# A change to a kernel

A Trainium2 kernel in raw Bass. Each change is traced through the code before it is run; then its result is given, and at the end why.

## The inputs

From the reference program:

~~~python
D_MODEL = 1024
BATCH = 1
SEQ = 512
DEPTH = 2
GRID_W = 64
CTX_LEN = 256
N_MIXERS = 2
RET_HEADS = 4
RET_QK_DIM = D_MODEL // RET_HEADS
RET_V_DIM = 2 * D_MODEL // RET_HEADS
RET_CHUNK = 128
ROPE_BASE = 10000.0
NA_HEADS = 16
NA_HEAD_DIM = D_MODEL // NA_HEADS
NA_MAX_KH = 8
NA_KW = 16
FFN_DIM = 2816
CONV_W = 3
NORM_EPS = 1e-6
kernel_name = "hybrid_retention_natten_convffn_dit"
_drawn_inputs = setup_inputs
def setup_inputs(seed: int = 0) -> dict:
    key = jax.random.key(seed)
    ks = jax.random.split(key, 24)
    f32 = jnp.float32
    n_ret = (DEPTH + 1) // 2
    n_na = DEPTH // 2
    kh = min(NA_MAX_KH, SEQ // GRID_W)
    nrm = lambda k, shape, fan_in: jax.random.normal(k, shape, f32) * fan_in ** -0.5
    hk = RET_HEADS * RET_QK_DIM
    hv = RET_HEADS * RET_V_DIM
    dlog0 = jnp.asarray(np.log(-np.log(1.0 - 2.0 ** (-5.0 - np.arange(RET_HEADS)))).astype(np.float32))
    return {
        "x": jax.random.normal(ks[0], (BATCH, SEQ, D_MODEL), f32),
        "c": jax.random.normal(ks[1], (BATCH, D_MODEL), f32),
        "ctx": jax.random.normal(ks[2], (BATCH, CTX_LEN, D_MODEL), f32),
        "c_ctx": jax.random.normal(ks[3], (D_MODEL,), f32),
        "ada_w": nrm(ks[4], (DEPTH, D_MODEL, 6 * D_MODEL), D_MODEL),
        "ada_b": 0.02 * jax.random.normal(ks[5], (DEPTH, 6 * D_MODEL), f32),
        "norm1_w": 1.0 + 0.02 * jax.random.normal(ks[6], (DEPTH, D_MODEL), f32),
        "norm2_w": 1.0 + 0.02 * jax.random.normal(ks[7], (DEPTH, D_MODEL), f32),
        "ret_w_in": nrm(ks[8], (n_ret, D_MODEL, 2 * hk + 2 * hv), D_MODEL),
        "ret_decay_fwd": dlog0[None] + 0.01 * jax.random.normal(ks[9], (n_ret, RET_HEADS), f32),
        "ret_decay_bwd": dlog0[None] + 0.01 * jax.random.normal(ks[10], (n_ret, RET_HEADS), f32),
        "ret_w_out": nrm(ks[11], (n_ret, hv, D_MODEL), hv),
        "na_w_qkv": nrm(ks[12], (n_na, D_MODEL, 3 * D_MODEL), D_MODEL),
        "na_rpb": 0.02 * jax.random.normal(ks[13], (n_na, NA_HEADS, 2 * kh - 1, 2 * NA_KW - 1), f32),
        "na_w_out": nrm(ks[14], (n_na, D_MODEL, D_MODEL), D_MODEL),
        "ffn_w_up": nrm(ks[15], (DEPTH, D_MODEL, 2 * FFN_DIM), D_MODEL),
        "ffn_conv_w": nrm(ks[16], (DEPTH, CONV_W, 2 * FFN_DIM), CONV_W),
        "ffn_conv_b": 0.02 * jax.random.normal(ks[17], (DEPTH, 2 * FFN_DIM), f32),
        "ffn_w_down": nrm(ks[18], (DEPTH, FFN_DIM, D_MODEL), FFN_DIM),
        "final_norm_w": 1.0 + 0.02 * jax.random.normal(ks[19], (D_MODEL,), f32),
    }
def setup_inputs(seed=0):
    import zlib
    import numpy as np
    out = dict(_drawn_inputs(seed))
    spreads = {}
    factors = {'norm1_w': 2.852,
     'norm2_w': 3.109,
     'na_rpb': 49.229,
     'ffn_conv_b': 3.662,
     'final_norm_w': 7.915}
    for name, (base, spread) in spreads.items():
        noise = np.random.default_rng([zlib.crc32(name.encode()), seed]).standard_normal(out[name].shape)
        drawn = base * np.exp(spread * noise) if base else spread * noise
        out[name] = __import__('jax').numpy.asarray(drawn.astype(out[name].dtype))
    for name, factor in factors.items():
        out[name] = (out[name] * factor).astype(out[name].dtype)
    return out
~~~

## The kernel

This version passes the check below. Parts that the changes do not touch are left out, as marked.

~~~python
from contextlib import ExitStack, contextmanager
import numpy as np
import concourse.bass as bass
from concourse import mybir
F32 = mybir.dt.float32
F32R = mybir.dt.float32r
ALU = mybir.AluOpType
ACT = mybir.ActivationFunctionType
P = 128
D = 1024
KC = D // P
LAT, CTX = 512, 256
TOK = LAT + CTX
ROWS, COLS = LAT // 64, 64
EPS = 1e-6
RH, RQK, RV = 4, 256, 512
VC = RV // P
TT = TOK // P
NH, ND, NKW = 16, 64, 16
NP = NH // 2
QB = 4
F = 2816
FC = F // P
GROUPS = (8, 8, 6)
UP_ADA, FIRST_ADA, DOWN_ADA = (1, 1, 1), (3, 3, 2), (2, 2, 2)
# ... lines 26 to 32 stand in the diff
OUT_ORDER = [(m, n) for m in range(4) for n in range(NP - 1)] + [(m, NP - 1) for m in range(4)]
OUT_ORDER += [(m, n) for m in range(4, KC) for n in range(NP)]
SMALL = (("cond", 16), ("norm_w", 40), ("ada_b", 96), ("dlog", 8), ("cos_r", 8), ("sin_r", 8),
         ("cos_c", 64), ("sin_c", 64), ("conv", 2 * FC * 8), ("ident", P))
NSMALL = sum(n for _, n in SMALL)
# ... lines 38 to 42 left out
    def up(self, k=1):
        self.n += k
        return self.now()
# ... lines 46 to 58 left out
class AccLine:
# ... lines 60 to 66 left out
        before = self.taken[i].now()
# ... lines 68 to 70 left out
        got = self.next(counted)
        self.turn = turn
        return got
    def steps_at(self, tiles0, tiles1):
        return [(self.full, tiles0 + tiles1), (self.taken[0], tiles0), (self.taken[1], tiles1)]
# ... lines 76 to 82 stand in the diff
            return ctx.enter_context(nc.semaphore(name))
        def sb(name, shape, dt=F32, stack=ctx):
            return stack.enter_context(nc.sbuf_tensor(name, shape, dt))
        with ExitStack() as part:
            x = sb("x", [P, KC, TOK], stack=part)
        pt_hi = sb("pt_hi", [P, TT, QB * P], F32R)
        pt_lo = sb("pt_lo", [P, TT, QB * P], F32R)
        h_hi = sb("h_hi", [P, KC, TOK], F32R)
        h_lo = sb("h_lo", [P, KC, TOK], F32R)
        raw = [sb(f"raw{i}", [P, D]) for i in range(2)]
        w_hi = [sb(f"w_hi{i}", [P, D], F32R) for i in range(2)]
        w_lo = [sb(f"w_lo{i}", [P, D], F32R) for i in range(2)]
        small = sb("small", [P, NSMALL])
        mod = sb("mod", [P, 2, 48, 2])
        norm_a = sb("norm_a", [P, KC, 2])
        silu_c = sb("silu_c", [P, KC, 2])
        nothing = sb("nothing", [P, 1])
        ones = sb("ones", [P, P])
        ss = sb("ss", [P, TOK])
        S = [sb(f"scratch{i}", [P, 1024 if i == 3 else 896]) for i in range(4)]
        mod_new = sb("mod_new", [P, 8, 2])
        lift = sb("lift", [P, KC])
        rms = sb("rms", [P, 8])
        at, cols = 0, {}
        for name, n in SMALL:
            cols[name] = small[:, at:at + n]
            at += n
        cond = cols["cond"].rearrange("p (k c) -> p k c", c=2)
        norm_w = cols["norm_w"].rearrange("p (n k) -> p n k", k=KC)
        ada_b = cols["ada_b"].rearrange("p (l j) -> p l j", l=2)
        conv = cols["conv"].rearrange("p (l f c) -> p l f c", l=2, c=8)
        ident = cols["ident"]
        with ExitStack() as stage:
            ada_raw = sb("ada_raw", [P, D], stack=stage)
# ... lines 117 to 122 stand in the diff
                vg_hi = sb("vg_hi", [P, VC * TOK], F32R, part)
                vg_lo = sb("vg_lo", [P, VC * TOK], F32R, part)
                vo = sb("vo", [P, VC, TOK], stack=part)
                p_hi = [sb(f"p_hi{i}", [P, LAT], F32R, part) for i in range(2)]
                p_lo = [sb(f"p_lo{i}", [P, LAT], F32R, part) for i in range(2)]
                dist = sb("dist", [P, 896], stack=part)
                near = sb("near", [P, 896], stack=part)
                far = sb("far", [P, 640], stack=part)
                logs = sb("logs", [P, RH, 8], stack=part)
                head_logs = sb("head_logs", [P, 8], stack=part)
            with ExitStack() as part:
                act_hi = sb("act_hi", [P, 8, TOK], F32R, part)
                act_lo = sb("act_lo", [P, 8, TOK], F32R, part)
# ... lines 136 to 141 left out
        with ExitStack() as stage:
# ... lines 143 to 147 left out
            nv_hi = sb("nv_hi", [P, TT, 2, P], F32R, stage)
            nv_lo = sb("nv_lo", [P, TT, 2, P], F32R, stage)
            prob = [sb(f"prob{a}", [P, TILES[a][1] * P + CTX], stack=stage) for a in range(QB)]
            bias = [sb(f"bias{i}", [P, 3, LAT], stack=stage) for i in range(2)]
            no_hi = sb("no_hi", [P, NP, LAT], F32R, stage)
            no_lo = sb("no_lo", [P, NP, LAT], F32R, stage)
            top = sb("top", [P, 2, 8], stack=stage)
        spare1, spare3 = [z[:, :] for z in spare1], [z[:, :] for z in spare3]
        spare2 = [z[:, 4:6, :].rearrange("p a t -> p (a t)") for z in (no_hi, no_lo)]
        acc = [ctx.enter_context(nc.psum_tensor(f"acc{i}", [P, 2 * LAT], F32)) for i in range(2)]
# ... lines 158 to 164 stand in the diff
        x_loaded = [sem(f"x_loaded{i}") for i in range(4)]
# ... lines 166 to 173 stand in the diff
        vec_step = sem("vec_step")
        sq_done, sq_added = sem("sq_done"), sem("sq_added")
        x_half, sq_half, spread_half = sem("x_half"), sem("sq_half"), sem("spread_half")
        sums_done, root_done, roots_ready, spread_done = sem("sums_done"), sem("root_done"), sem("roots_ready"), sem("spread_done")
        norm_t, h_hi_done, h_lo_done = sem("norm_t"), sem("h_hi_done"), sem("h_lo_done")
        dist_ready, decay_exp = sem("dist_ready"), sem("decay_exp")
        v_used, v_full, v_hi_done, v_lo_done = sem("v_used"), sem("v_full"), sem("v_hi_done"), sem("v_lo_done")
        rope_done, qk_hi_done, qk_lo_done = sem("rope_done"), sem("qk_hi_done"), sem("qk_lo_done")
        p_hi_done, p_lo_done, pv_done, o_taken = sem("p_hi_done"), sem("p_lo_done"), sem("pv_done"), sem("o_taken")
        gate_mul, gate_hi, gate_lo = sem("gate_mul"), sem("gate_hi"), sem("gate_lo")
        conv_done, silu_done, act_mul = sem("conv_done"), sem("silu_done"), sem("act_mul")
        act_hi_done, act_lo_done = sem("act_hi_done"), sem("act_lo_done")
        rel_in, bias_done, parked = sem("rel_in"), sem("bias_done"), sem("parked")
        x_back = [sem("x_back0"), sem("x_back1")]
        n_hi_done = sem("n_hi_done")
        s_full, s_taken, max_done, exp_done = sem("s_full"), sem("s_taken"), sem("max_done"), sem("exp_done")
        prob_done, pt_hi_done = sem("prob_done"), sem("pt_hi_done")
        npv_done, no_taken = sem("npv_done"), sem("no_taken")
        q_full, q_taken, out_used = sem("q_full"), sem("q_taken"), sem("out_used")
        x_ready, x_out = sem("x_ready"), sem("x_out")
# ... lines 194 to 197 left out
        def value_groups(first):
            a0 = [(4 + j, acc[0][:, j * LAT:(j + 1) * LAT]) for j in range(2)]
            if not first:
                return a0, [], [(t, o_ps[:, t, :]) for t in range(4)]
            return a0, [(j, acc[1][:, j * LAT:(j + 1) * LAT]) for j in range(2)], [(t, o_ps[:, t, :]) for t in (2, 3)]
        def score_place(i, c0, n):
            at = (i % 2) * LAT + c0
            return acc[1][:, at:at + n]
        block = ctx.enter_context(nc.Block())
        @block.sync
        def _(sp):
# ... lines 209 to 216 stand in the diff
                if k in (0, 2):
                    sp.dma_start(raw[k // 2][:, :], weights[k // 2, :, :]).then_inc(raw_in[k // 2], 16)
            with sp.Fori(1, CHUNKS // 2) as i:
                for slot in range(2):
                    sp.wait_ge(lo_split, i * 2 + (slot - 1))
                    sp.dma_start(raw[slot][:, :], weights[bass.ds(i * 2 + slot, 1), :, :].rearrange("a p n -> p (a n)"))\
                      .then_inc(raw_in[slot], 16)
            for k in range(KC):
                sp.wait_ge(x_ready, k + 1)
                sp.dma_start(out[:, k, :], x[:, k, 0:LAT]).then_inc(x_out, 16)
            sp.wait_ge(x_out, 16 * KC)
        @block.gpsimd
        def _(pool):
# ... lines 230 to 236 stand in the diff
                pool.dma_start(ada_raw[:, :], ada[bass.ds(i, 1), :, :].rearrange("a p n -> p (a n)")).then_inc(ada_in, 16)
            pool.wait_ge(norm_t, 2 * KC + 1)
            pool.dma_start(masks[:, :, :], masks_in).then_inc(masks_loaded, 16)
            zeros = [nv_hi[:, :, :, :].bitcast(F32), nv_lo[:, :, :, :].bitcast(F32)] + [prob[a][:, :] for a in range(QB)]
            zeros += [bias[i][:, :, :] for i in range(2)]
            for z in zeros:
                nc.gpsimd.memset(z, 0.0).then_inc(set_up, 1)
            pool.wait_ge(norm_t, 3 * KC)
            pool.dma_start(park, x[:, :, 0:LAT]).then_inc(parked, 16)
            rels, biases, taken = Tally(), Tally(), Tally()
            def load_rel(c, hh):
                pool.dma_start(rel[hh][:, :], bias_in[bass.ds(c * 2 + hh, 1), :, :].rearrange("a p n -> p (a n)"))\
# ... lines 249 to 271 left out
            pool.dma_start(x[:, 0:4, 0:LAT], park[:, 0:4, :]).then_inc(x_back[0], 16)
            pool.dma_start(x[:, 4:KC, 0:LAT], park[:, 4:KC, :]).then_inc(x_back[1], 16)
        @block.tensor
        def _(pe):
            A = AccLine()
            chunk, diags, halves = Tally(), Tally(), Tally()
            squares_added, h_split, p_split, gates_split, act_split = (Tally() for _ in range(5))
# ... lines 279 to 298 left out
            def product(tile, w, blocks, hi, lo, parts, ready=None):
                last = len(blocks) - 1
                for n, b in enumerate(blocks):
                    if ready is not None:
                        ready(n)
                    for m, (wt, mv) in enumerate(((w[0], hi), (w[0], lo), (w[1], hi))):
                        for c0, cn, _ in parts:
                            mm = nc.tensor.matmul(tile[:, c0:c0 + cn], wt[:, b * P:(b + 1) * P], mv[:, n, c0:c0 + cn],
                                                  start=(n == 0 and m == 0), stop=(n == last and m == 2))
                mm.then_inc(acc_full, 1)
            def project(hi, lo, parts, ready=None):
                w = next_chunk()
# ... lines 311 to 339 stand in the diff
                mm.then_inc(shift_made, 1)
            def token_sums(n, width):
                pe.wait_ge(sq_added, squares_added.up(n))
                for t in range(width // P):
                    mm = nc.tensor.matmul(sums[:, 2 * t:2 * t + 2], ss[:, t * P:(t + 1) * P], ones[:, 0:2], start=True, stop=True)
                mm.then_inc(sums_done, 1)
            def spread_roots(parts, twice=False):
                pe.wait_ge(roots_ready, diags.up())
                for t in range((parts[-1][0] + parts[-1][1]) // P):
                    mm = nc.tensor.matmul(spread[:, t * P:(t + 1) * P], rms[:, t:t + 1].to_broadcast([P, P]), ident,
                                          start=True, stop=True)
                    if twice and t == LAT // P - 1:
                        mm.then_inc(spread_half, 1)
                mm.then_inc(spread_done, 1)
            def idle(n, what=None, place=None):
                what = ident if what is None else what
                for _ in range(n):
                    nc.tensor.matmul(o_ps[:, 2, 0:P] if place is None else place, what, what, start=True, stop=True)
# ... lines 358 to 361 left out
            def final_sums(width, ends=False):
# ... lines 363 to 365 left out
                pe.wait_ge(sq_added, squares_added.up(KC) - 1)
                for t in range(width // P):
                    mm = nc.tensor.matmul(sums[:, 2 * t:2 * t + 2], ss[:, t * P:(t + 1) * P], ones[:, 0:2],
                                          start=(t == 0), stop=False)
                mm.then_inc(sq_added, 1)
                keep_busy(4)
                pe.wait_ge(sq_half, halves.up())
                for t in range(width // P):
                    if t == half // P:
                        pe.wait_ge(sq_done, squares_added.now())
                    mm = nc.tensor.matmul(sums[:, 2 * t:2 * t + 2], S[1][:, t * P:(t + 1) * P], ones[:, 0:2],
                                          start=False, stop=(t == width // P - 1))
                mm.then_inc(sums_done, 1)
            def project_two(parts, ready, spare, tiles=None):
# ... lines 380 to 383 left out
                for n in range(KC):
                    ready(n)
                    for tile, w in jobs:
                        for m, (wt, mv) in enumerate(((w[0], h_hi), (w[0], h_lo), (w[1], h_hi))):
                            for c0, cn, _ in parts:
                                mm = nc.tensor.matmul(tile[:, c0:c0 + cn], wt[:, n * P:(n + 1) * P], mv[:, n, c0:c0 + cn],
                                                      start=(n == 0 and m == 0), stop=(n == KC - 1 and m == 2))
                        if n == KC - 1:
                            mm.then_inc(acc_full, 1)
            def h_ready(first):
                return lambda n: pe.wait_ge(h_lo_done, first + n + 1)
# ... lines 395 to 404 left out
            def token_values(first, ready):
                groups = value_groups(first)
                open_at(0)
                if first:
                    open_at(1)
                for s in range(4):
                    wh, wl = next_chunk()
                    for d in range(2):
                        k, last = 2 * s + d, s == 3 and d == 1
                        if ready is not None:
                            ready(k)
                        for group, full in zip(groups, (acc_full, acc_full, v_full)):
                            for t, tile in group:
                                for m, (hs, ws) in enumerate(((h_hi, wh), (h_lo, wh), (h_hi, wl))):
                                    mm = nc.tensor.matmul(tile, hs[:, k, t * P:(t + 1) * P], ws[:, d * RV:(d + 1) * RV],
# ... lines 420 to 432 stand in the diff
                    pe.wait_ge(acc_taken[1], before)
                    pe.wait_ge(qk_lo_done, qk_split.up(4))
                elif i > 1:
                    pe.wait_ge(acc_taken[1], before - 1)
                for k0, q0, qn, c0, _, _, _ in BLOCKS[i]:
                    tile = score_place(i, c0, qn)
                    for d in range(2):
                        for m, (kt, q_left) in enumerate(((qk_hi, qk_hi), (qk_hi, qk_lo), (qk_lo, qk_hi))):
                            mm = nc.tensor.matmul(tile, kt[:, d, k0:k0 + P], q_left[:, 2 + d, q0:q0 + qn],
                                                  start=(d == 0 and m == 0), stop=(d == 1 and m == 2))
                mm.then_inc(acc_full, 1)
            def values(i):
                context = i == 6
                pe.wait_ge(p_lo_done, p_split.up())
                for vc in range(VC):
                    tile = acc[0][:, vc * CTX:(vc + 1) * CTX] if context else o_ps[:, vc, :]
                    for n, (_, _, qn, p0, _, _, t) in enumerate(BLOCKS[i]):
                        c0 = t * RV + vc * P
                        for m, (vt, pt) in enumerate(((vg_hi, p_hi), (vg_hi, p_lo), (vg_lo, p_hi))):
                            mm = nc.tensor.matmul(tile, vt[:, c0:c0 + P], pt[i % 2][:, p0:p0 + qn],
                                                  start=((context or i == 0) and n == 0 and m == 0),
                                                  stop=(i >= 5 and n == len(BLOCKS[i]) - 1 and m == 2))
                mm.then_inc(acc_full if context else pv_done, 1)
# ... lines 456 to 458 left out
            def head_attention(first):
# ... lines 460 to 465 left out
                pe.wait_ge(v_lo_done, v_split.up(2 if first else 4))
# ... lines 467 to 478 left out
            def out_projection(final=False):
# ... lines 480 to 483 left out
                if final:
                    w = next_chunk()
                    tiles = []
                    for n0, n1 in ((0, VC - 1), (VC - 1, VC)):
                        pe.wait_ge(gate_lo, gates_split.up(n1 - n0))
                        for m in range(2):
                            if n0 == 0:
                                tiles.append(open_acc())
                            for n in range(n0, n1):
                                for p, (wt, mv) in enumerate(((w[0], hi), (w[0], lo), (w[1], hi))):
                                    for c0, cn, _ in PARTS:
                                        mm = nc.tensor.matmul(tiles[m][:, c0:c0 + cn], wt[:, (m * VC + n) * P:(m * VC + n + 1) * P],
# ... lines 496 to 703 left out
        def _(act):
# ... lines 705 to 707 left out
            squares_added, normed, dists, ropes, p_split, value_steps, o_left = (Tally() for _ in range(7))
            gated_chunks, gates_split, convs, products, decays = Tally(), Tally(), Tally(), Tally(), Tally()
            v_chunks, v_ends, x_halves = Tally(), Tally(), Tally()
            def split(spare=None):
                r = raw_slot[0]
                raw_slot[0] = 1 - r
                if spare is None:
                    i = slot[0]
                    slot[0] = 1 - i
                act.wait_ge(raw_in[r], raws[r].up(16))
                nc.scalar.activation(w_hi[i][:, :] if spare is None else spare[0], raw[r][:, :], ACT.Copy).then_inc(hi_split, 1)
# ... lines 719 to 726 left out
            def squares(src, n, width, loaded=None):
                for k in range(n):
                    if loaded is not None and k % 2 == 0:
                        act.wait_ge(loaded[k // 2], 16)
                    if k >= 2:
                        act.wait_ge(sq_added, squares_added.now() + k - 1)
                    nc.scalar.activation(S[k % 2][:, 0:width], src[:, k, 0:width], ACT.Square).then_inc(sq_done, 1)
                squares_added.up(n)
            def load_root():
                nc.scalar.activation(nothing[:, :], ones[:, 0:1], ACT.Sqrt)
            def root(n, width, loaded=False):
                if not loaded:
                    load_root()
                act.wait_ge(sums_done, roots.up())
                t = width // P
                nc.scalar.activation(rms[:, 0:t], sums[:, 0:2 * t].rearrange("p (t c) -> p t c", c=2)[:, :, 0],
                                     ACT.Sqrt, bias=EPS, scale=1.0 / n).then_inc(root_done, 1)
# ... lines 744 to 746 left out
            def final_square(i, after, m0, j, width, place=None):
                act.wait_ge(acc_taken[i], after)
                act.wait_ge(sq_added, squares_added.up() - 2)
                xm = x[:, bass.ds(m0 + j, 1), 0:width].rearrange("p a t -> p (a t)")
                nc.scalar.activation(S[j % 2 if place is None else place][:, 0:width], xm, ACT.Square)\
                  .then_inc(sq_done, 1)
            def last_square(i, after, width):
                half = LAT if width == TOK else LAT // 2
                act.wait_ge(sq_added, squares_added.up() - 2)
                act.wait_ge(x_half, x_halves.up())
                nc.scalar.activation(S[1][:, 0:half], x[:, KC - 1, 0:half], ACT.Square).then_inc(sq_half, 1)
# ... lines 758 to 770 stand in the diff
                        ins = nc.scalar.activation(S[k % 2][:, c0:c0 + cn], S[2 + k % 2][:, c0:c0 + cn], ACT.Identity,
                                                   scale=norm_a[:, k, c:c + 1], bias=mod[:, 0, k, c:c + 1])
# ... lines 773 to 778 stand in the diff
                        value_split()
            def norm(layer, shift, parts):
                width = TOK if len(parts) > 1 else LAT
                root(D, width, True)
                for k in range(KC):
                    act.wait_ge(norm_t, normed.up())
                    for c0, cn, c in parts:
                        ins = nc.scalar.activation(h_hi[:, k, c0:c0 + cn], S[2 + k % 2][:, c0:c0 + cn], ACT.Identity,
                                                   bias=mod[:, layer, shift + k, c:c + 1])
                    ins.then_inc(h_hi_done, 1)
            def key_hi(j):
                i, tile = wait_full()
                nc.scalar.activation(qk_hi[:, j, LAT:TOK], tile[:, LAT:TOK], ACT.Copy).then_inc(qk_hi_done, 1)
                split()
                act.wait_ge(rope_done, ropes.up())
                nc.scalar.activation(qk_hi[:, j, 0:LAT], S[2][:, 0:LAT], ACT.Copy).then_inc(qk_hi_done, 1)
# ... lines 795 to 801 left out
            def take_values(first):
                for group, n in zip(value_groups(first), (0, 1, None)):
# ... lines 804 to 807 left out
                    for t, tile in group:
                        nc.scalar.activation(vg_hi[:, t * RV:(t + 1) * RV], tile, ACT.Copy).then_inc(v_hi_done, 1)
# ... lines 810 to 825 left out
            def decay_tables():
                act.wait_ge(dist_ready, dists.up())
                nc.scalar.activation(near[:, :], S[0][:, :], ACT.Exp, scale=head_logs[:, 0:1]).then_inc(decay_exp, 1)
                nc.scalar.activation(S[1][:, :], S[1][:, :], ACT.Exp, scale=head_logs[:, 1:2]).then_inc(decay_exp, 1)
# ... lines 830 to 835 left out
            def gate(g, i, tile):
                nc.scalar.activation(S[2 + g % 2][:, 0:TOK], tile[:, 0:TOK], ACT.Silu).then_inc(acc_taken[i], 1)
# ... lines 838 to 878 left out
            def ffn(layer, parts, ends):
                width = parts[-1][0] + parts[-1][1]
                def inner(f, splits, spare=None):
                    nc.scalar.activation(nothing[:, :], silu_c[:, 0, 0:1], ACT.Silu)
                    for j in range(2):
# ... lines 884 to 888 left out
                        for c0, cn, c in parts:
                            ins = nc.scalar.activation(u[j][:, c0 + c + 1:c0 + c + 1 + cn], tile[:, c0:c0 + cn], ACT.Copy)
                        ins.then_inc(acc_taken[i], 1)
# ... lines 892 to 895 left out
                    nc.scalar.activation(S[2][:, 0:w], S[0][:, 0:w], ACT.Silu).then_inc(silu_done, 1)
# ... lines 897 to 900 left out
                    nc.scalar.activation(act_hi[:, bass.ds(f, 1), 0:width].rearrange("p a t -> p (a t)"),
                                         S[3][:, 0:width], ACT.Copy).then_inc(act_hi_done, 1)
                for n, size in enumerate(GROUPS):
# ... lines 904 to 923 left out
                    if last:
                        for m in range(2):
# ... lines 926 to 930 left out
                            if m:
                                last_square(t, after, width)
                            else:
                                final_square(t, after, 6, m, width)
                            if not ends and m == 0:
# ... lines 936 to 944 stand in the diff
            head_front(True)
            head_attention(True)
            steps = [(raws[0], 128), (raws[1], 128), (squares_added, VC), (dists, 1), (decays, 4), (ropes, 4), (p_split, 7)]
            steps += [(value_steps, 6), (o_left, 1), (gated_chunks, 4), (gates_split, 4), (v_chunks, 3), (v_ends, 1)]
            with turns(act, RH - 1, A.steps_at(*HEAD_A) + [(roots, 1)] + steps):
# ... lines 950 to 970 left out
            def exps(i):
# ... lines 972 to 976 left out
                nc.scalar.activation(prob[a][:, c0:c0 + wn], S[i % 2][:, 0:wn], ACT.Exp, bias=top[:, i % 2, 1:2],
                                     accum_out=top[:, i % 2, 2:3])
                nc.scalar.activation(prob[a][:, c1:c1 + CTX], S[i % 2][:, wn:wn + CTX], ACT.Exp, bias=top[:, i % 2, 1:2],
                                     accum_out=top[:, i % 2, 3:4]).then_inc(exp_done, 1)
# ... lines 981 to 991 left out
            def take_values():
                _, tile = wait_at(1)
                nc.scalar.activation(S[2][:, 0:TOK], tile[:, 0:TOK], ACT.Copy).then_inc(acc_taken[1], 1)
                split()
            def take_keys(i, hh, full, splits=1):
                if hh == 0:
                    act.wait_ge(acc_full, full)
                for half in range(2):
                    nc.scalar.activation(nk_hi[half * ND:(half + 1) * ND, hh, :], acc[i][hh * ND:(hh + 1) * ND, 0:TOK],
                                         ACT.Copy).then_inc(n_hi_done, 1)
# ... lines 1002 to 1076 left out
        def _(dve):
            A = AccLine()
            hi_splits, slot, raw_slot = Tally(), [0], [0]
            h_split, ada_loads, own_steps, squares_made, h_hi_made, ada_made = (Tally() for _ in range(6))
# ... lines 1081 to 1083 left out
            def step(ins):
                ins.then_inc(vec_step, 1)
                dve.wait_ge(vec_step, own_steps.up())
            def split(spare=None):
                r = raw_slot[0]
                raw_slot[0] = 1 - r
                if spare is None:
                    i = slot[0]
                    slot[0] = 1 - i
                hi, lo = (w_hi[i][:, :], w_lo[i][:, :]) if spare is None else spare
                dve.wait_ge(hi_split, hi_splits.up())
                nc.vector.tensor_tensor(lo, raw[r][:, :], hi.bitcast(F32), ALU.subtract).then_inc(lo_split, 1)
# ... lines 1096 to 1102 left out
            def add_squares(n, width):
                for k in range(n):
                    dve.wait_ge(sq_done, squares_made.up())
                    if k == 0:
                        ins = nc.vector.tensor_copy(ss[:, 0:width], S[0][:, 0:width])
                    else:
                        dve.wait_ge(sq_added, squares_made.now() - 1)
                        ins = nc.vector.tensor_tensor(ss[:, 0:width], ss[:, 0:width], S[k % 2][:, 0:width], ALU.add)
                    ins.then_inc(sq_added, 1)
            def add_square(j, width):
                dve.wait_ge(sq_done, squares_made.up())
                dve.wait_ge(sq_added, squares_made.now() - 1)
                nc.vector.tensor_tensor(ss[:, 0:width], ss[:, 0:width], S[j][:, 0:width], ALU.add).then_inc(sq_added, 1)
            def one_over(width):
                t = width // P
                dve.wait_ge(root_done, roots.up())
                nc.vector.reciprocal(rms[:, 0:t], rms[:, 0:t]).then_inc(roots_ready, 1)
            def rooted():
# ... lines 1121 to 1169 stand in the diff
                split()
                normed.up(KC)
                h_split.up(KC)
            def start_logs():
                dve.wait_ge(set_up, 2)
                dve.wait_ge(logs_done, 1)
                step(nc.vector.tensor_scalar(logs[:, :, 0:2], logs[:, :, 0:2], -1.0, None, ALU.mult))
                nc.vector.tensor_scalar(logs[:, :, 2:3], logs[:, :, 0:1], 512.0, None, ALU.mult)
                nc.vector.tensor_scalar(logs[:, :, 3:4], logs[:, :, 1:2], -1.0, None, ALU.mult)
                nc.vector.tensor_scalar(logs[:, :, 4:5], logs[:, :, 1:2], 256.0, None, ALU.mult)
                step(nc.vector.memset(logs[:, :, 5:8], 0.0))
            def ada_step(j, waste, conds=2):
                dve.wait_ge(ada_in, ada_loads.up(16))
# ... lines 1183 to 1185 left out
                nc.vector.tensor_tensor_reduce(ada_raw[:, :], ada_raw[:, :], silu_rows[:, 0, :], 1.0, 0.0, ALU.mult, ALU.add,
                                               mod_new[:, j, 0:1]).then_inc(ada_used, 1)
                ada_made.up()
            def take_ada(layer, j, n, conds=2):
                dve.wait_ge(ada_used, ada_made.now())
# ... lines 1191 to 1193 left out
            def norm(layer, which, shift, parts, by_column):
# ... lines 1195 to 1205 left out
                def scaled(k):
                    for c0, cn, c in parts:
# ... lines 1208 to 1213 left out
                        ins = nc.vector.scalar_tensor_tensor(o, a, norm_a[:, k, c:c + 1], b, ALU.mult, ALU.mult)
                    ins.then_inc(norm_t, 1)
                scaled(0)
                scaled(1)
                for k in range(KC):
                    dve.wait_ge(norm_t, normed.up())
                    dve.wait_ge(h_hi_done, h_hi_made.up())
                    for c0, cn, c in parts:
                        ins = nc.vector.scalar_tensor_tensor(h_lo[:, k, c0:c0 + cn], S[2 + k % 2][:, c0:c0 + cn],
                                                             mod[:, layer, shift + k, c:c + 1],
                                                             h_hi[:, k, c0:c0 + cn].bitcast(F32), ALU.add, ALU.subtract)
                    ins.then_inc(h_lo_done, 1)
                    if k + 2 < KC:
                        dve.wait_ge(h_lo_done, h_split.up())
# ... lines 1228 to 1712 left out
    for first in (0, 16, 48):
# ... lines 1714 to 1726 left out
def kernel(**inputs):
# ... lines 1728 to 1731 left out
    x_in = np.ascontiguousarray(by_feature(tokens).transpose(0, 2, 1))
    weights = weight_stream(a["ret_w_in"][0], a["ret_w_out"][0], a["na_w_qkv"][0], a["na_w_out"][0],
                            a["ffn_w_up"], a["ffn_w_down"])
    ada = np.ascontiguousarray(a["ada_w"].transpose(0, 2, 1)).reshape(96, P, D)
    turned = tiled(a["ada_w"][0, :, :D]).reshape(KC, P, D)
    ada_first = np.stack([z for k in range(KC) for z in (ada[KC + k], turned[k] if k in PE_SHIFTS else ada[k])])
    norm_w = np.stack([a["norm1_w"][0], a["norm1_w"][1], a["norm2_w"][0], a["norm2_w"][1], a["final_norm_w"]])
    taps = np.concatenate([a["ffn_conv_w"], a["ffn_conv_b"][:, None]], 1)
    taps = taps.reshape(2, 4, 2, FC, P).transpose(4, 0, 3, 2, 1)
    cos_r, sin_r, cos_c, sin_c = rope_tables()
    parts = {
        "cond": by_feature(np.stack([a["c"][0], a["c_ctx"]])).transpose(0, 2, 1),
        "norm_w": by_feature(norm_w),
        "ada_b": a["ada_b"].reshape(2, 48, P).transpose(2, 0, 1),
        "dlog": np.broadcast_to(np.stack([a["ret_decay_fwd"][0], a["ret_decay_bwd"][0]], 1)[None], (P, RH, 2)),
        "cos_r": cos_r, "sin_r": sin_r, "cos_c": cos_c, "sin_c": sin_c,
        "conv": taps, "ident": np.eye(P, dtype=np.float32),
# ... lines 1749 to 1755 stand in the diff
    park = nc.dram_tensor("park_dram", (P, KC, LAT), F32, kind="Internal").ap()
    out = nc.dram_tensor("out_dram", (P, KC, LAT), F32, kind="ExternalOutput").ap()
    backbone(nc, *aps, park, out)
    r = run_bass_kernel_spmd(nc, [{f"in_{n}_dram": v for n, v in arrays.items()}], core_ids=[0])
    y = r.results[0]["out_dram"]
    return np.ascontiguousarray(y.transpose(2, 1, 0)).reshape(1, LAT, D)
~~~

## The check

Each version is built for the chip and then run in the instruction-level simulator with its race detector on. The run must end, and the outputs must be finite and agree with the reference within bounds. A version can fail by a data race, a semaphore race, a deadlock, NaN or inf, wrong values, a read of memory that it has not written, or a refusal by the build. The simulator fills memory that was never written with NaN and refuses most reads of bytes that still belong to an earlier tile.

## Change 1, to the kernel above

~~~diff
--- before.py
+++ after.py
@@ -26,7 +26,8 @@
 OUT_SLOTS = 4
 CHUNKS = RH * (12 + OUT_SLOTS) + 2 * (2 * FC + 8 * len(GROUPS)) + 3 * NP + 8
 PARTS = ((0, LAT, 0), (LAT, CTX, 1))
-PE_SHIFTS = (1, 2, 4, 6, 7)
+PE_SHIFTS = (0, 1, 2, 7)
+POOL_ROWS = ((3, 1), (4, 1), (5, 1), (7, 0))
 WIN = ((0, 24), (8, 32), (24, 32), (40, 24))
 TILES = ((0, 2), (0, 3), (1, 3), (2, 2))
 MASKS = (0, 1, 1, 2)
@@ -76,7 +77,7 @@
     def steps(self, tiles, extra0=0):
         assert tiles % 2 == 0
         return [(self.full, tiles + extra0), (self.taken[0], tiles // 2 + extra0), (self.taken[1], tiles // 2)]
-def backbone(nc, x_in, weights, ada_first, ada, cond_rows, small_in, bias_in, masks_in, park, out):
+def backbone(nc, x_in, weights, ada_first, ada, small_in, bias_in, masks_in, park, out):
     ctx = ExitStack()
     with ctx:
         def sem(name):
@@ -117,6 +118,9 @@
             silu_rows = sb("silu_rows", [P, 2, D], stack=stage)
             with ExitStack() as part:
                 ada_start = [sb(f"ada_start{k}", [P, 2, D], stack=part) for k in range(KC)]
+                row_mul = [sb("row_mul0", [P, D], stack=part)]
+                sb("kept_for_dist", [P, 896], stack=part)
+                row_mul.append(sb("row_mul1", [P, D], stack=part))
             with ExitStack() as part:
                 qk_hi = sb("qk_hi", [P, 4, TOK], F32R, part)
                 qk_lo = sb("qk_lo", [P, 4, TOK], F32R, part)
@@ -158,7 +162,8 @@
         o_ps = ctx.enter_context(nc.psum_tensor("o_ps", [P, VC, LAT], F32))
         sums = o_ps[:, 3, 0:2 * TT]
         spread = o_ps[:, 0:2, :].rearrange("p a t -> p (a t)")
-        shifts = [o_ps[:, n % 2, 2 * n:2 * n + 2] for n in range(len(PE_SHIFTS))]
+        shifts = [o_ps[:, bank, 2 * n:2 * n + 2] for n, bank in enumerate((2, 1, 0, 1))]
+        row_sums = head_logs[:, :].rearrange("p (r c) -> p r c", c=2)
         acc_full = sem("acc_full")
         acc_taken = [sem("acc_taken0"), sem("acc_taken1")]
         const_in, masks_loaded = sem("const_in"), sem("masks_loaded")
@@ -166,8 +171,9 @@
         raw_in = [sem("raw_in0"), sem("raw_in1")]
         hi_split, lo_split = sem("hi_split"), sem("lo_split")
         ada_start_in = [sem(f"ada_start_in{k}") for k in range(KC)]
-        rows_in, ada_in, ada_used = sem("rows_in"), sem("ada_in"), sem("ada_used")
-        rows_done, logs_done, start_rows = sem("rows_done"), sem("logs_done"), sem("start_rows")
+        ada_in, ada_used = sem("ada_in"), sem("ada_used")
+        rows_made, rows_done, logs_done = sem("rows_made"), sem("rows_done"), sem("logs_done")
+        rows_mul, rows_summed, rows_ready = sem("rows_mul"), sem("rows_summed"), sem("rows_ready")
         shift_made, shift_taken, spread_copied, h_made = sem("shift_made"), sem("shift_taken"), sem("spread_copied"), sem("h_made")
         set_up = sem("set_up")
         cond_done = sem("cond_done")
@@ -209,8 +215,6 @@
             sp.dma_start(small[:, :], small_in).then_inc(const_in, 16)
             for i in range(4):
                 sp.dma_start(x[:, 2 * i:2 * i + 2, :], x_in[:, 2 * i:2 * i + 2, :]).then_inc(x_loaded[i], 16)
-            for c in range(2):
-                sp.dma_start(silu_rows[:, c, :], cond_rows[c, :].partition_broadcast(P)).then_inc(rows_in, 16)
             for k in range(KC):
                 sp.dma_start(ada_start[k][:, :, :], ada_first[2 * k:2 * k + 2, :, :].rearrange("a p n -> p a n"))\
                   .then_inc(ada_start_in[k], 16)
@@ -230,7 +234,29 @@
             nc.gpsimd.memset(ones[:, :], 1.0).then_inc(set_up, 1)
             nc.gpsimd.iota(dist[:, :], pattern=[[1, 896]], base=-384, channel_multiplier=-1,
                            allow_small_or_imprecise_dtypes=True).then_inc(set_up, 1)
-            pool.wait_ge(start_rows, 1)
+            def rooted_x(k):
+                if k >= 2:
+                    pool.wait_ge(h_made, k - 1)
+                nc.gpsimd.tensor_tensor(S[2 + k % 2][:, 0:TOK], x[:, k, :], ss[:, :], ALU.mult).then_inc(norm_t, 1)
+            def row(r):
+                k, which = POOL_ROWS[r]
+                place = ada_start[k][:, which, :]
+                pool.wait_ge(ada_start_in[k], 16)
+                if r >= 2:
+                    pool.wait_ge(rows_summed, 2 * r - 3)
+                nc.gpsimd.tensor_tensor(row_mul[r % 2][:, :], place, silu_rows[:, 1, :], ALU.mult).then_inc(rows_mul, 1)
+                nc.gpsimd.tensor_tensor(place, place, silu_rows[:, 0, :], ALU.mult).then_inc(rows_mul, 1)
+            pool.wait_ge(rows_done, 2)
+            pool.wait_ge(spread_copied, 1)
+            for k in range(3):
+                rooted_x(k)
+            for r in range(3):
+                row(r)
+                rooted_x(r + 3)
+            row(3)
+            rooted_x(6)
+            rooted_x(7)
+            pool.wait_ge(h_lo_done, KC)
             pool.dma_start(ada_raw[:, :], ada[0, :, :]).then_inc(ada_in, 16)
             with pool.Fori(1, 80) as i:
                 pool.wait_ge(ada_used, i)
@@ -311,29 +337,40 @@
                 product(open_acc(), w, range(KC), hi, lo, parts, ready)
             def start():
                 pe.wait_ge(set_up, 1)
-                idle(16, ones[:, :])
+                idle(8, ones[:, :])
                 pe.wait_ge(const_in, 16)
-                for k in range(2, KC):
+                pe.wait_ge(cond_done, 1)
+                for c in range(2):
+                    for k in range(KC):
+                        mm = nc.tensor.matmul(acc[c][:, k * P:(k + 1) * P], silu_c[:, k, c:c + 1].to_broadcast([P, P]), ident,
+                                              start=True, stop=True)
+                mm.then_inc(rows_made, 1)
+                for k in range(4, 6):
                     pe.wait_ge(sq_added, k)
-                    idle(3)
-                token_sums(KC, TOK)
-                idle(4)
+                    idle(2)
+                first_sums()
+                idle(3)
                 pe.wait_ge(root_done, 1)
-                idle(4)
+                idle(1)
                 spread_roots(PARTS)
-                idle(5)
-                pe.wait_ge(cond_done, 1)
-                shift_row(1)
-                idle(4)
-                shift_row(2)
-                idle(12)
+                pe.wait_ge(rows_done, 2)
+                for k in PE_SHIFTS[:3]:
+                    shift_row(k)
+                    idle(3, None, acc[0][:, 0:P])
+            def first_sums():
+                pe.wait_ge(sq_added, squares_added.up(KC) - 2)
+                for n, z in enumerate((ss, S[2], S[3])):
+                    if n:
+                        pe.wait_ge(sq_done, KC - 2 + n)
+                    for t in range(TT):
+                        mm = nc.tensor.matmul(sums[:, 2 * t:2 * t + 2], z[:, t * P:(t + 1) * P], ones[:, 0:2],
+                                              start=(n == 0 and t == 0), stop=(n == 2 and t == TT - 1))
+                    mm.then_inc(sq_added if n < 2 else sums_done, 1)
             def shift_row(k):
                 n = PE_SHIFTS.index(k)
                 pe.wait_ge(ada_start_in[k], 16)
-                if n == 0:
+                if n == 1:
                     pe.wait_ge(spread_copied, 1)
-                elif n > 1:
-                    pe.wait_ge(shift_taken, n - 1)
                 for j in range(KC):
                     mm = nc.tensor.matmul(shifts[n], ada_start[k][:, 1, j * P:(j + 1) * P], silu_c[:, j, :],
                                           start=(j == 0), stop=(j == KC - 1))
@@ -420,13 +457,10 @@
                                                           start=(k == 0 and m == 0), stop=(last and m == 2))
                             if last and group:
                                 mm.then_inc(full, 1)
-                        if first and k == 4:
-                            idle(9, None, o_ps[:, 0, P:2 * P])
-                            shift_row(PE_SHIFTS[4])
+                        if first and k == 3:
+                            shift_row(PE_SHIFTS[3])
                     if s < 3:
                         mm.then_inc(v_used, 1)
-                    if first and s < 2:
-                        shift_row(PE_SHIFTS[2 + s])
             def scores(i):
                 _, _, before, _ = A.next_at(1)
                 if i == 0:
@@ -758,13 +792,19 @@
                 act.wait_ge(acc_taken[i], after)
                 nc.scalar.activation(S[1][:, half:width], x[:, KC - 1, half:width], ACT.Square).then_inc(sq_done, 1)
             def start_norm():
+                split()
                 act.wait_ge(spread_done, 1)
                 nc.scalar.activation(ss[:, :], spread[:, 0:TOK], ACT.Copy).then_inc(spread_copied, 1)
                 nc.scalar.activation(logs[:, :, 0:2], cols["dlog"].rearrange("p (h c) -> p h c", c=2), ACT.Exp)\
                   .then_inc(logs_done, 1)
-                split()
+                def sum_row(r):
+                    k, which = POOL_ROWS[r]
+                    for n, z in enumerate((row_mul[r % 2][:, :], ada_start[k][:, which, :])):
+                        act.wait_ge(rows_mul, 2 * r + 1 + n)
+                        nc.scalar.activation(z, z, ACT.Copy, accum_out=row_sums[:, r, 1 - n:2 - n]).then_inc(rows_summed, 1)
                 for k in range(KC):
                     act.wait_ge(norm_t, normed.up())
+                    act.wait_ge(rows_ready, k + 1)
                     if k >= 2:
                         act.wait_ge(h_lo_done, k - 1)
                     for c0, cn, c in PARTS:
@@ -773,6 +813,10 @@
                     ins.then_inc(h_made, 1)
                     act.wait_ge(h_made, k + 1)
                     nc.scalar.activation(h_hi[:, k, :], S[k % 2][:, 0:TOK], ACT.Copy).then_inc(h_hi_done, 1)
+                    if k in (2, 3, 4):
+                        sum_row(k - 2)
+                    if k == 6:
+                        sum_row(3)
                     if k == 1:
                         split()
                     elif k in (3, 5, 7):
@@ -936,9 +980,13 @@
                                 split(spare2)
             act.wait_ge(const_in, 16)
             nc.scalar.activation(silu_c[:, :, :], cond, ACT.Silu).then_inc(cond_done, 1)
-            squares(x, KC, TOK, x_loaded)
-            act.wait_ge(rows_in, 32)
-            nc.scalar.activation(silu_rows[:, :, :], silu_rows[:, :, :], ACT.Silu).then_inc(rows_done, 1)
+            for k in range(KC):
+                if k % 2 == 0:
+                    act.wait_ge(x_loaded[k // 2], 16)
+                if k >= 4:
+                    act.wait_ge(sq_added, k - 3)
+                nc.scalar.activation(S[k % 4][:, 0:TOK], x[:, k, :], ACT.Square).then_inc(sq_done, 1)
+            squares_added.up(KC)
             act.wait_ge(set_up, 1)
             root(D, TOK)
             start_norm()
@@ -1121,49 +1169,63 @@
                 dve.wait_ge(spread_done, roots.now())
             def start_norm():
                 own_shift = lambda k: mod[:, 0, k, :]
-                def row(k, r, made):
+                def row(k, r, made, between=None):
                     place = ada_start[k][:, r, :]
                     step(nc.vector.tensor_tensor_reduce(ada_raw[:, :], place, silu_rows[:, 1, :], 1.0, 0.0, ALU.mult,
                                                         ALU.add, mod_new[:, made, 1:2]))
+                    if between is not None:
+                        between(TOK)
                     step(nc.vector.tensor_tensor_reduce(place, place, silu_rows[:, 0, :], 1.0, 0.0, ALU.mult, ALU.add,
                                                         mod_new[:, made, 0:1]))
-                def scale(k):
-                    dve.wait_ge(ada_start_in[k], 16)
-                    row(k, 0, k)
-                    made = nc.vector.tensor_scalar(norm_a[:, k, :], mod_new[:, k, :], lift[:, k:k + 1], norm_w[:, 0, k:k + 1],
-                                                   ALU.add, ALU.mult)
-                    if k == KC - 1:
-                        made.then_inc(start_rows, 1)
+                def norm_scale(k, made):
+                    nc.vector.tensor_scalar(norm_a[:, k, :], made, lift[:, k:k + 1], norm_w[:, 0, k:k + 1],
+                                            ALU.add, ALU.mult).then_inc(rows_ready, 1)
                 def shift(k):
                     if k in PE_SHIFTS:
                         n = PE_SHIFTS.index(k)
                         dve.wait_ge(shift_made, n + 1)
-                        nc.vector.tensor_scalar(own_shift(k), shifts[n], ada_b[:, 0, k:k + 1], None, ALU.add)\
-                          .then_inc(shift_taken, 1)
+                        nc.vector.tensor_scalar(own_shift(k), shifts[n], ada_b[:, 0, k:k + 1], None, ALU.add)
+                    elif (k, 1) in POOL_ROWS:
+                        r = POOL_ROWS.index((k, 1))
+                        dve.wait_ge(rows_summed, 2 * r + 2)
+                        nc.vector.tensor_scalar(own_shift(k), row_sums[:, r, :], ada_b[:, 0, k:k + 1], None, ALU.add)
                     else:
                         made = (k + KC // 2) % KC
                         row(k, 1, made)
                         nc.vector.tensor_scalar(own_shift(k), mod_new[:, made, :], ada_b[:, 0, k:k + 1], None, ALU.add)
-                def rooted_x(k):
-                    nc.vector.tensor_tensor(S[2 + k % 2][:, 0:TOK], x[:, k, :], ss[:, :], ALU.mult).then_inc(norm_t, 1)
                 def low(k):
                     dve.wait_ge(h_hi_done, h_hi_made.up())
                     nc.vector.tensor_tensor(h_lo[:, k, :], S[k % 2][:, 0:TOK], h_hi[:, k, :].bitcast(F32), ALU.subtract)\
                       .then_inc(h_lo_done, 1)
                 step(nc.vector.tensor_scalar(lift[:, :], ada_b[:, 0, KC:2 * KC], 1.0, None, ALU.add))
-                add_squares(KC, TOK)
-                dve.wait_ge(rows_done, 1)
-                scale(0)
-                one_over(TOK)
-                shift(0)
-                split()
-                dve.wait_ge(spread_copied, 1)
-                rooted_x(0)
-                for k in range(1, KC):
-                    scale(k)
+                for k in range(KC - 2):
+                    dve.wait_ge(sq_done, squares_made.up())
+                    if k == 0:
+                        ins = nc.vector.tensor_copy(ss[:, :], S[0][:, 0:TOK])
+                    else:
+                        dve.wait_ge(sq_added, k)
+                        ins = nc.vector.tensor_tensor(ss[:, :], ss[:, :], S[k % 4][:, 0:TOK], ALU.add)
+                    ins.then_inc(sq_added, 1)
+                squares_made.up(2)
+                dve.wait_ge(rows_made, 1)
+                for c in range(2):
+                    nc.vector.tensor_copy(silu_rows[:, c, :], acc[c][:, :]).then_inc(rows_done, 1)
+                dve.wait_ge(rows_done, 2)
+                for k in range(KC):
+                    if (k, 0) not in POOL_ROWS:
+                        dve.wait_ge(ada_start_in[k], 16)
+                        row(k, 0, k, one_over if k == 0 else None)
+                    if k == 0:
+                        split()
+                    else:
+                        low(k - 1)
                     shift(k)
-                    rooted_x(k)
-                    low(k - 1)
+                    if (k, 0) in POOL_ROWS:
+                        r = POOL_ROWS.index((k, 0))
+                        dve.wait_ge(rows_summed, 2 * r + 2)
+                        norm_scale(k, row_sums[:, r, :])
+                    else:
+                        norm_scale(k, mod_new[:, k, :])
                     if k in (2, 4, 6):
                         split()
                 low(KC - 1)
@@ -1749,7 +1811,7 @@
     }
     small = np.concatenate([np.ascontiguousarray(parts[n]).reshape(P, -1) for n, _ in SMALL], 1)
     arrays = {"x_in": x_in, "weights": weights, "ada_first": ada_first, "ada": ada[2 * KC:].copy(),
-              "cond_rows": np.stack([a["c"][0], a["c_ctx"]]), "small": np.ascontiguousarray(small),
+              "small": np.ascontiguousarray(small),
               "bias": relative(a["na_rpb"][0]), "masks": mask_tables()}
     nc = bacc.Bacc("TRN2", target_bir_lowering=False, num_devices=1)
     aps = [nc.dram_tensor(f"in_{n}_dram", v.shape, F32, kind="ExternalInput").ap() for n, v in arrays.items()]
~~~

### Trace

1. The hunks, in order.
- `PE_SHIFTS` becomes (0, 1, 2, 7); `POOL_ROWS` is new.
- The `cond_rows` input goes.
- `row_mul0`, `kept_for_dist` and `row_mul1` join `ada_start` in the first `part`.
- `shifts` move to `o_ps` banks 2, 1, 0, 1; `row_sums` is a view of `head_logs`.
- Semaphores: `rows_in` and `start_rows` go; `rows_made`, `rows_mul`, `rows_summed` and `rows_ready` come.
- SP loses the `silu_rows` loads.
- Pool gains `rooted_x` and `row`, and waits on `h_lo_done`.
- PE builds the condition rows in `acc`, gains `first_sums`, and `shift_row` loses its `shift_taken` wait.
- `token_values` keeps one `shift_row`, at k == 3.
- ACT: an earlier `split`, `sum_row`, squares over four scratches.
- DVE: six adds, copies of `acc` to `silu_rows`, a new main loop.
- The host array dictionary loses `cond_rows`.

2. Do the overlays keep `dist`? In KiB from the start of the part: `ada_start` 0-64, `row_mul0` 64-68, `kept_for_dist` 68-71.5, `row_mul1` 71.5-75.5. The second part: five 12 KiB tensors 0-60, `p_hi` 60-64, `p_lo` 64-68, `dist` 68-71.5, `near` 71.5-75, `far` 75-77.5, then `logs` and `head_logs`. `dist`, filled early by the iota, is untouched. `logs` and `row_sums` lie beyond 77.5, clear of `row_mul1`. The peak does not grow.

3. Is `silu_rows` correct and ordered? The stationary operand is `silu_c[:, k, c:c+1]` broadcast and the moving one is `ident`, so every output row at column k*128+n holds `silu_c[n, k]`: the same feature order as the transposed `ada` rows. Each `start=True` clears bits, not data, so neighbours in a bank survive. PE waits `cond_done` and `const_in`; DVE waits `rows_made` 1, copies, and `rows_done` reaches 2. Pool and PE both wait 2. PE's idles before that wait hit `o_ps` bank 2, not `acc`; those into `acc[0]` come after it. Closed.

4. Squares. ACT writes S[k%4]; k=4 waits `sq_added` 1 (the S[0] copy), k=7 waits 4 (the S[3] add). DVE adds k=0..5, reaching 6. PE waits 8-2=6, sums `ss` (to 7), waits `sq_done` 7 for S[2] (to 8), then `sq_done` 8 for S[3], and increments `sums_done`. PE's increments follow all six DVE ones. Tallies advance by 8 on ACT and PE and by 6+2 on DVE. Only the first matmul has `start`, and later columns have clear bits, so they overwrite and then accumulate, as the Trainium skill's PSUM page states. Closed.

5. PSUM banks of the shifts. `shift_row(0)` writes bank 2 while ACT may copy banks 0 and 1: disjoint. n=1 waits `spread_copied` and writes bank 1 while DVE may read bank 2. n=2 writes bank 0 while DVE may read bank 1. Does n=3, again bank 1, collide with DVE reading `shifts[1]`, now that `shift_taken` is gone? It stands after `ready(3)`; `h_lo_done` 4 comes from `low(3)`, which DVE issues in trip k=4, after `shift(1)` and `shift(2)`. The value matmuls into bank 2 are gated by the first `h_lo_done`, which depends through `rows_ready` on `shift(0)`. Closed on both.

6. Does `mm.then_inc(v_used, 1)` attach wrongly at s=1? `shift_row` has its own local `mm`; the outer `mm` is the last value matmul of d=1, so the increment still marks the use of that chunk. Whether the builder objects to attaching it after later instructions were emitted is not shown; the object is simply held.

7. Could the three-way loop deadlock? First trips: Pool does x0 and x1, then x2 after `h_made` 1. ACT k=0 needs `norm_t` 1 and `rows_ready` 1; DVE supplies it from PE's shift 0 and its own row. Middle: after k=2 ACT runs `sum_row(0)`, needing `rows_mul` 1 and 2, which Pool issues right after x2. DVE k=3 passes `low(2)`, then `rows_summed` 2. Pool x3 needs `h_made` 2. ACT k=3 then `sum_row(1)`; DVE k=4 needs 4. Pool x4 needs `h_made` 3, row 2 needs `rows_summed` 1; ACT k=4 then `sum_row(2)`; DVE k=5 needs 6. Last: x5 needs `h_made` 4; row 3 needs `rows_summed` 3; x6 needs 5. After k=6 ACT runs `sum_row(3)`; DVE k=7 takes shift 7 from PE's `shift_made` 4 and scale 7 at `rows_summed` 8; x7 needs `h_made` 6. PE issues shift 7 having needed `h_lo_done` 4 and `ada_start_in[7]`. No cycle.

8. Reuse of buffers. `row_mul[0]` is rewritten by r=2 after `rows_summed` 1, its first sum; `row_mul[1]` by r=3 after 3, r=1's first sum. Scratch S[2+k%2] is rewritten after `h_made` k-1, when ACT has read trip k-2. S[2] and S[3] were last read by PE before `sums_done`, and Pool starts after `spread_copied`, which follows it. The same chain covers `ss` and, through ACT's `x_loaded` waits, `x`.

9. Pool's second multiply writes `place`, which the first reads, with no wait between. Each Q7 core serves its own 16 partitions in FIFO order, by the Trainium skill's GPSIMD page, and neither instruction reads another core's output. The hazard is a write after a read inside one core, so order likely holds there; the detector's view of it is open. DVE reads the other half of `ada_start[k]` and PE reads half 1 of tile 7 while Pool changes half 0: disjoint.

10. Values. `sum_row` n=0 sums the condition-1 product into column 1, n=1 into column 0, matching `mod_new`. Rows (3,1), (4,1), (5,1) are plain since none is in `PE_SHIFTS`; row 6 stays on DVE in `mod_new` slot 2, already consumed. `norm_scale` increments after `shift` in DVE order, so ACT sees both.

11. Late edges. `ada_raw`, DVE's scratch, is reloaded by Pool only after `h_lo_done` 8, after the last row. `norm_t` still gains 8, now from Pool; later DVE increments follow through ACT's chain. Splits keep their number, with ACT's first merely earlier. The host dictionary and the argument order agree. `head_logs`' later writer is left out; the printed DVE loop consumes all `row_sums` before it ends.

12. Weighing: no fault was found. The riskiest new access is PE's second write to bank 1 in `shift_row(7)`, closed by `ready(3)` before it. What remains is the detector's view of Pool's in-place multiply and the late `then_inc`. The forecast is a pass.

Verdict before the run: it passes the check (chance of passing: 85 in 100).

### Result

The version passed the check. It also gave the right result on a Trainium2 chip.

## Why change 1 passed

A near version failed with a data race:

~~~text
PsumBankConflict: PSUM bank conflict (core 0): PE WRITE(o_ps) and the earlier DVE READ(o_ps) both use PSUM bank 7, partitions 0-31, and nothing orders them: the earlier instruction is DVE instruction #23 and engine PE is only synchronized with DVE instructions through #22.
Prior Instruction I-7330 : DVE TensorScalarPtr wait:S[shift_made]>=2 out=[dt.float32@mod_set+2:[[192, 128], [1, 2]]] in=[dt.float32@o_ps_set+1538:[[2048, 128], [1, 2]], dt.float32@small_set+57:[[784, 128], [1, 1]]] op0=AluOpType.add reverse0=False op1=AluOpType.bypass reverse1=False apply_transpose=False is_tensor_scalar_addr=False is_scalar_tensor_tensor=False is_tensor_tensor_scan=False negate_second_output=False 
[cut]
~~~

From that version to this one:

~~~diff
--- before.py
+++ after.py
@@ -163,5 +163,5 @@
         sums = o_ps[:, 3, 0:2 * TT]
         spread = o_ps[:, 0:2, :].rearrange("p a t -> p (a t)")
-        shifts = [o_ps[:, (n + 2) % 4, 2 * n:2 * n + 2] for n in range(len(PE_SHIFTS))]
+        shifts = [o_ps[:, bank, 2 * n:2 * n + 2] for n, bank in enumerate((2, 1, 0, 1))]
         row_sums = head_logs[:, :].rearrange("p (r c) -> p r c", c=2)
         acc_full = sem("acc_full")
@@ -370,5 +370,5 @@
                 n = PE_SHIFTS.index(k)
                 pe.wait_ge(ada_start_in[k], 16)
-                if n == 2:
+                if n == 1:
                     pe.wait_ge(spread_copied, 1)
                 for j in range(KC):
~~~

The easiest place to break is a PSUM bank shared by a shift sum and a value tile. In the first head, `value_groups` uses `o_ps` banks 2 and 3. PE opens them after `h_lo_done` 1, which comes from `low(0)`. In trip k=1, DVE issues `low(k - 1)` before `shift(k)`, so that wait says nothing about the read of `shifts[1]`.

The near version had `(n + 2) % 4`, which put `shifts[1]` in `o_ps` bank 3. The message's read at offset 1538 is 3*512+2, exactly that slice. After four banks of `acc`, it is PSUM bank 7. The DVE read waits on `shift_made` 2, as `shift(1)` does. The message names this read as #23. Likely #22 is `low(0)` and the PE write is a value matmul for token tile 3; the part of the message shown does not print either instruction.

Here `enumerate((2, 1, 0, 1))` puts the three later sums outside banks 2 and 3. `shifts[0]` may stay in bank 2 because DVE reads it before `low(0)`. Bank 1 belongs to `spread`, hence the `spread_copied` wait at `n == 1`. The second use of bank 1 follows `h_lo_done` 4, issued after `shift(1)`. The deciding rule, in the message and the PSUM page, is that accesses of two engines must be ordered per bank and 32-partition quadrant, not per address.

The trace in hindsight. The forecast was right. Step 5 decided it: it ordered both uses of bank 1, and tied the bank 2 value matmuls to `shift(0)` through the first `h_lo_done`. It did not say that the value tiles also take bank 3, or that `shifts[1]` and `shifts[2]` must stay out of banks 2 and 3 because `low(0)` precedes `shift(1)`. Step 12 therefore ranked `shift_row(7)` as riskiest, while the near version failed at the read of `shifts[1]`. Step 6 left open how the builder treats the late `then_inc`, and step 12 the detector's view of Pool's in-place multiply; the pass settles both for this build. Step 11 left the later writer of `head_logs` to unprinted lines.

To carry over. When small PSUM sums are moved between banks, list every later matmul into each bank and check that the semaphore it waits on, directly or through another engine, is incremented by the vector read of the sum or by a compute instruction (not a trailing nop) after it, in that engine's own issue order.
